# A change to a kernel

A Trainium2 kernel in Tile for eight cores. Each change is traced through the code before it is run; then its result is given, and at the end why.

## The inputs

From the reference program:

~~~python
D_MODEL = 2048
BATCH = 1
SEQ = 256
DEPTH = 2
N_MIXERS = 2
EPS = 1e-6
DA_HEADS = 8
DA_HEAD_DIM = 128
DA_V_DIM = 2 * DA_HEAD_DIM
DA_QK_WIDTH = DA_HEADS * 2 * DA_HEAD_DIM
DA_V_WIDTH = DA_HEADS * DA_V_DIM
ROPE_THETA = 500000.0
ROPE_DIM = DA_HEAD_DIM // 4
Q_BLOCK = 128
SSM_D_INNER = 2 * D_MODEL
SSM_HEAD_DIM = 64
SSM_HEADS = SSM_D_INNER // SSM_HEAD_DIM
SSM_GROUPS = 8
SSM_HPG = SSM_HEADS // SSM_GROUPS
SSM_D_STATE = 128
SSM_CONV = 4
SSM_CHUNK = 128
SSM_CONV_DIM = SSM_D_INNER + 2 * SSM_GROUPS * SSM_D_STATE
SSM_IN_DIM = SSM_D_INNER + SSM_CONV_DIM + SSM_HEADS
D_FF = 4 * D_MODEL
N_ATTN_LAYERS = (DEPTH + 1) // 2
N_SSM_LAYERS = DEPTH // 2
kernel_name = "hybrid_diffattn_mamba2_sqrelu"
_drawn_inputs = setup_float32
def setup_float32(seed: int = 0) -> dict:
    key = jax.random.key(0)
    ks = jax.random.split(key, 20)
    f32 = jnp.float32
    nrm = lambda k, shape, scale: jax.random.normal(k, shape, f32) * scale
    dt0 = jnp.exp(jax.random.uniform(ks[11], (N_SSM_LAYERS, SSM_HEADS), f32, math.log(1e-3), math.log(1e-1)))
    return {
        "x": nrm(ks[0], (BATCH, SEQ, D_MODEL), 1.0),
        "mixer_norm": 1.0 + nrm(ks[1], (DEPTH, D_MODEL), 0.02),
        "mlp_norm": 1.0 + nrm(ks[2], (DEPTH, D_MODEL), 0.02),
        "attn_w_qkv": nrm(ks[3], (N_ATTN_LAYERS, D_MODEL, 2 * DA_QK_WIDTH + DA_V_WIDTH), D_MODEL ** -0.5),
        "attn_q_norm": 1.0 + nrm(ks[4], (N_ATTN_LAYERS, DA_HEAD_DIM), 0.02),
        "attn_k_norm": 1.0 + nrm(ks[5], (N_ATTN_LAYERS, DA_HEAD_DIM), 0.02),
        "attn_lambda": nrm(ks[6], (N_ATTN_LAYERS, 4, DA_HEAD_DIM), 0.1),
        "attn_subln": 1.0 + nrm(ks[7], (N_ATTN_LAYERS, DA_V_DIM), 0.02),
        "attn_w_o": nrm(ks[8], (N_ATTN_LAYERS, DA_V_WIDTH, D_MODEL), DA_V_WIDTH ** -0.5),
        "ssm_w_in": nrm(ks[9], (N_SSM_LAYERS, D_MODEL, SSM_IN_DIM), D_MODEL ** -0.5),
        "ssm_conv_w": nrm(ks[10], (N_SSM_LAYERS, SSM_CONV, SSM_CONV_DIM), SSM_CONV ** -0.5),
        "ssm_conv_b": nrm(ks[12], (N_SSM_LAYERS, SSM_CONV_DIM), 0.02),
        "ssm_dt_bias": dt0 + jnp.log(-jnp.expm1(-dt0)),
        "ssm_a_log": jnp.log(jax.random.uniform(ks[13], (N_SSM_LAYERS, SSM_HEADS), f32, 1.0, 16.0)),
        "ssm_d": 1.0 + nrm(ks[14], (N_SSM_LAYERS, SSM_HEADS), 0.02),
        "ssm_norm": 1.0 + nrm(ks[15], (N_SSM_LAYERS, SSM_D_INNER), 0.02),
        "ssm_w_out": nrm(ks[16], (N_SSM_LAYERS, SSM_D_INNER, D_MODEL), SSM_D_INNER ** -0.5),
        "mlp_w1": nrm(ks[17], (DEPTH, D_MODEL, D_FF), D_MODEL ** -0.5),
        "mlp_w2": nrm(ks[18], (DEPTH, D_FF, D_MODEL), D_FF ** -0.5),
    }
def setup_float32(seed=0):
    import zlib
    import numpy as np
    out = dict(_drawn_inputs(seed))
    spreads = {}
    factors = {'attn_q_norm': 3.415,
     'attn_k_norm': 3.028,
     'attn_subln': 3.479,
     'ssm_conv_b': 4.205,
     'ssm_d': 8.0,
     'ssm_norm': 5.602}
    for name, (base, spread) in spreads.items():
        noise = np.random.default_rng([zlib.crc32(name.encode()), seed]).standard_normal(out[name].shape)
        drawn = base * np.exp(spread * noise) if base else spread * noise
        out[name] = __import__('jax').numpy.asarray(drawn.astype(out[name].dtype))
    for name, factor in factors.items():
        out[name] = (out[name] * factor).astype(out[name].dtype)
    return out
def setup_inputs():
    return {k: jnp.asarray(v).astype(jnp.bfloat16) for k, v in setup_float32(0).items()}
~~~

## The kernel

This version passes the check below. Parts that the changes do not touch are left out, as marked.

~~~python
import math
import ml_dtypes
import numpy as np
import concourse.bass as bass
from concourse import mybir
ALL = ("core_a", "core_b", "hbm")
BF = mybir.dt.bfloat16
F32 = mybir.dt.float32
ACT = mybir.ActivationFunctionType
ALU = mybir.AluOpType
GROUPS = [list(range(8))]
EPS = 1e-6
NEG = -1.0e30
LAM0 = 0.8 - 0.6 * math.exp(0.0)
# ... lines 15 to 25 left out
def _consts():
    i = np.arange(128)
    ident = np.eye(128)
# ... lines 29 to 33 left out
    ones = np.ones((128, 128))
    cb = np.concatenate([ident, tri, mask_kq, mask_qk, inv_d, ones, sel], axis=1)
# ... lines 36 to 38 left out
    cs = np.concatenate([c, c, -s, s], axis=1).reshape(2, 128, 64).transpose(1, 0, 2).reshape(128, 128)
    return cb.astype(ml_dtypes.bfloat16), np.ascontiguousarray(cs).astype(np.float32)
def kernel(tc, ins, outs):
    nc = tc.nc
    cb_np, cs_np = _consts()
    cb_d = nc.inline_tensor(cb_np, name="kconst_b")
    cs_d = nc.inline_tensor(cs_np, name="kconst_f")
    sync_info = mybir.DependencyInfo(mybir.DependencyClass.Sync, mybir.DependencyReason.DATA)
    with (
        tc.sbuf_pool(name="const", bufs=1) as cp,
        tc.sbuf_pool(name="wts", bufs=1) as wp,
        tc.sbuf_pool(name="act", bufs=2) as ap_,
        tc.psum_pool(name="pfill", bufs=3) as pfill,
        tc.psum_pool(name="pmm", bufs=3) as pmm,
        tc.psum_pool(name="paux", bufs=2) as paux,
        tc.manual_schedule(engines={mybir.EngineType.PE, mybir.EngineType.DVE, mybir.EngineType.Activation}),
# ... lines 55 to 62 stand in the diff
            clock[0] += ns
            while True:
                due = [e for e in pending if e[0] <= clock[0]]
                if not due:
                    return
                e = min(due, key=lambda e: e[0])
                pending.remove(e)
                e[1]()
        def later(ns, fn):
            e = [clock[0] + ns, fn]
            pending.append(e)
            return e
        def force(e):
            if e in pending:
                pending.remove(e)
                e[1]()
        def co(ns, gen):
            def step():
                w = next(gen, None)
                if w is not None:
                    later(w, step)
            later(ns, step)
# ... lines 85 to 89 left out
        def drive(gen):
            for ns in gen:
                tick(ns)
        def take(gen, ns):
            while ns > 0:
                w = next(gen, None)
                if w is None:
                    return
                ns -= w
                tick(w)
        def chain(*gens):
            for g in gens:
                yield from g() if callable(g) else g
# ... lines 103 to 117 stand in the diff
        def wload(out, in_, paced=True):
            d = nc.sync.dma_start(out=out, in_=in_)
            if paced and len(wloads) >= 3:
                tc.add_manual_dep(d.ins, wloads[-3].ins.name, sync_info, reason="pace")
            wloads.append(d)
        def kp(ap):
            return ap.rearrange("(k p) f -> p k f", p=128)
        wqk = wp.tile([128, 16, 512], BF, name="wqk", tag="wz")
        wv = wp.tile([128, 16, 256], BF, name="wv", tag="wv")
        wq_d = kp(ins["attn_w_qkv"][0])
        for kg in range(4):
# ... lines 129 to 167 stand in the diff
            (2, ins["ssm_norm"][0].rearrange("(c p) -> c p", p=128), 4),
            (6, cw[:, bass.ds(gpid * 128 + 4096, 128)], 4),
            (10, cw[:, bass.ds(gpid * 128 + 5120, 128)], 4),
        ):
# ... lines 172 to 189 stand in the diff
        def load_mlp(l):
            w1[l] = wp.tile([128, 16, 1024], BF, name="w1")
            w2[l] = wp.tile([128, 8, 2048], BF, name="w2")
            d1, d2 = kp(ins["mlp_w1"][l]), kp(ins["mlp_w2"][l])
            for f in range(4):
                for kg in range(4):
                    ks = slice(4 * kg, 4 * kg + 4)
# ... lines 197 to 205 left out
        for _ in range(6):
            nc.tensor.matmul(wps[:], lhsT=warm[:], rhs=warm[:].unsqueeze(1).broadcast_to([128, 4, 128]), start=True, stop=True)
        nc.vector.memset(eps_t[:], EPS)
        xbc = cp.tile([128, 6, 259], BF, name="xbc")
        nc.vector.memset(xbc[:, :, 0:3], 0.0)
        identf = cp.tile([128, 128], F32, name="identf")
        nc.vector.tensor_copy(identf[:], ident)
        vec = cp.tile([128, 128], F32, name="vec")
        vps = aux_tile((128, 32), BF)
        nc.tensor.transpose(vps[:], vrows[:], ident[:32, :32])
        nc.vector.tensor_copy(vec[:, 0:32], vps[:])
        def vcol(key, c=0):
            return vec[:, vidx[key] + c:vidx[key] + c + 1]
        def rsqrt_act(out, in_, scale):
            nc.scalar.activation(out, in_, ACT.Ln, bias=eps_t[:out.shape[0]], scale=scale)
# ... lines 221 to 234 stand in the diff
                c = 4 * g + j
                nc.tensor.transpose(tp[:, j], xt[h][:, 128 * c:128 * c + 128], ident)
        def x_gain(h, g, tp):
            gain = vec[:, vidx[("mix", 0)] + 4 * g:vidx[("mix", 0)] + 4 * g + 4]
            nc.vector.tensor_tensor(xg[:, 4 * g:4 * g + 4, 128 * h:128 * h + 128], tp[:], gain.unsqueeze(2).broadcast_to([128, 4, 128]), ALU.mult)
        for g in range(4):
# ... lines 241 to 248 stand in the diff
            for k in range(16):
                nc.tensor.matmul(ps_qk[h][:], lhsT=xg[:, k, 128 * h:128 * h + 128], rhs=wqk[:, k], start=k == 0, stop=k == 15)
                yield 263
        vtile = fill_tile()
        def v_gen(h):
            ps_v[h] = vtile[:, 256 * h:256 * h + 256]
            for k in range(16):
                nc.tensor.matmul(ps_v[h], lhsT=xg[:, k, 128 * h:128 * h + 128], rhs=wv[:, k], start=k == 0, stop=k == 15)
                yield 131
        for _ in qk_gen(0):
            pass
        for _ in v_gen(0):
            pass
        gqk = cp.tile([128, 2, 128], F32, name="gqk")
# ... lines 263 to 284 stand in the diff
            for c in range(16):
                nc.tensor.transpose(tp[:, c], x_own[h][:, 128 * c:128 * c + 128], ident[:16, :16])
            h_own[h] = ap_.tile([128, 16, 16], F32, name=f"hown{h}", bufs=2)
            nc.vector.tensor_copy(h_own[h][:], tp[:])
        kT = cp.tile([128, 2, 256], F32, name="kT")
        vt = cp.tile([128, 2, 256], BF, name="vt")
        def attn_pre(h, mid=None):
            ssq = ap_.tile([128, 4], F32, name="ssq")
            sj = ap_.tile([128, 2, 128], F32, name="sj", tag="xw", bufs=1)
            for c in range(4):
                blk = ps_qk[h][:, 128 * c:128 * c + 128]
                nc.scalar.activation(sj[:, c % 2], blk, ACT.Square, accum_out=ssq[:, c:c + 1])
            r4 = ap_.tile([128, 4], F32, name="r4")
            nc.scalar.activation(r4[:], ssq[:], ACT.Ln, bias=eps_t[:], scale=rx2[h][:])
# ... lines 299 to 304 stand in the diff
            nsin = csf[:, h, 32:48].unsqueeze(1).broadcast_to([128, 4, 16])
            psin = csf[:, h, 48:64].unsqueeze(1).broadcast_to([128, 4, 16])
            nc.vector.tensor_tensor(t2[:, :, 0:16], qn[:, :, 16:32], nsin, ALU.mult)
# ... lines 308 to 315 stand in the diff
            return qn, r4
        def attn_v(h):
            nc.scalar.activation(vt[:, h], ps_v[h], ACT.Copy, scale=rx[h][:])
        def nop():
            pass
        def attn_core(h, qr, r4, hooks, res):
# ... lines 322 to 333 stand in the diff
            for c in range(2):
                nc.tensor.matmul(scv[:, c, 0:128 * nk], lhsT=qT[:, c], rhs=kT[:, c, 0:128 * nk], start=True, stop=False, skip_group_check=True)
                nc.tensor.matmul(scv[:, c, 128 * h:128 * h + 128], lhsT=ident, rhs=mask_qk, start=False, stop=True, skip_group_check=True)
            nmax = ap_.tile([128, 2], F32, name="nmax")
            nc.vector.reduce_max(nmax[:], scv[:, :, 0:128 * nk], axis=mybir.AxisListType.X, negate=True)
            nc.vector.tensor_tensor(nmax[:], nmax[:], r4[:, 0:2], ALU.mult)
            pe = ap_.tile([128, 2, 256], F32, name="pexp", tag="b2", bufs=4)
            psm = ap_.tile([128, 2], F32, name="psm")
            for c in range(2):
                nc.scalar.activation(pe[:, c, 0:128 * nk], scv[:, c, 0:128 * nk], ACT.Exp, bias=nmax[:, c:c + 1], scale=r4[:, c:c + 1], accum_out=psm[:, c:c + 1])
# ... lines 344 to 347 left out
            nc.vector.tensor_scalar(rho[:], psm[:, 0:1], rs[:, 1:2], nlam[:], ALU.mult, ALU.mult)
            am = ap_.tile([128, 256], BF, name="am", bufs=1)
            nc.vector.scalar_tensor_tensor(am[:, 0:128 * nk], pe[:, 1, 0:128 * nk], rho[:], pe[:, 0, 0:128 * nk], ALU.mult, ALU.add)
            r02 = ap_.tile([128, 1], F32, name="r02")
            nc.vector.tensor_scalar(r02[:], rs[:, 0:1], rs[:, 0:1], 1.0 / 256, ALU.mult, ALU.mult)
            hook("pre_aT")
            tp2 = aux_tile((128, 2, 128), BF)
            for j in range(nk):
                nc.tensor.transpose(tp2[:, j], am[:, 128 * j:128 * j + 128], ident)
# ... lines 357 to 371 stand in the diff
                for v in range(2):
                    nc.tensor.matmul(sp[:], lhsT=osq[:, v], rhs=ones[:, 0:1], start=v == 0, stop=v == 1)
                rr = ap_.tile([128, 1], F32, name="rr")
                nc.scalar.activation(rr[:], sp[:], ACT.Ln, bias=eps_t[:], scale=r02[:])
                nc.scalar.activation(rr[:], rr[:], ACT.Exp, scale=-0.5)
                nc.vector.tensor_scalar_mul(rr[:], rr[:], rs[:, 0:1])
                return rr[:]
            yield from tok_out(res, [oT[:, k] for k in range(2)], lambda k: wo[:, k], rr_fn)
        def tok_out(res, lts, wv_, scale_fn=None):
            send = ap_.tile([128, 2048], BF, name="send")
            n = len(lts)
            scale = None
            for j in range(4):
                ps = mm_tile()
# ... lines 386 to 390 left out
                dst = send[:, 512 * j:512 * j + 512]
# ... lines 392 to 398 left out
        class Exchange:
            def __init__(self, h, out_name="g", out_shape=(128, 8, 256), tag="g"):
                self.h = h
                self.recv = ap_.tile([128, 2048], BF, name="recv")
                self.g = ap_.tile(list(out_shape), BF, name=out_name, tag=tag)
                self.cm = tc.collective(replica_groups=GROUPS, shared_outs=[self.recv[:], self.g[:]], sems=2, stream=f"s{h}")
                self.cc = self.cm.__enter__()
            def a2a(self, send):
                s = self.cc.sems[0]
                inc = self.cc.remote_dma_broadcast_einops(self.recv[:], send[:], remote_sem=s, rearrange="R (S t) d -> S (R t) d")
                self.cc.wait_inc(s, inc, acquire=[self.recv[:]])
                return self.recv
            def ag(self, own, repeat):
                s = self.cc.sems[1]
                inc = self.cc.remote_dma_broadcast_einops(self.g[:], own, remote_sem=s, repeat=repeat)
                self.cc.wait_inc(s, inc, acquire=[self.g[:]])
                self.cm.__exit__(None, None, None)
            def ag_norm(self, hb):
# ... lines 417 to 429 stand in the diff
        def mean_sq(sq):
            ms = aux_tile((128, 16))
            for c in range(16):
                nc.tensor.matmul(ms[:], lhsT=inv_d, rhs=sq[:, c], start=c == 0, stop=c == 15)
            return ms
        def gain3(gkey):
            return vec[:, vidx[gkey]:vidx[gkey] + 16].unsqueeze(2).broadcast_to([128, 16, 16])
        def gather_mix(ex, gkey, res):
            h = ex.h
            hn_own, sq = own_sum(h, ex.recv)
# ... lines 440 to 446 left out
            hb = ap_.tile([128, 16, 16], BF, name="hb", bufs=1)
# ... lines 448 to 450 left out
        def gather_mlp(ex, gkey, res):
            h = ex.h
            hn_own, sq = own_sum(h, ex.recv)
            hb = ap_.tile([128, 16, 16], BF, name="hb", bufs=1)
            nc.vector.tensor_tensor(hb[:], hn_own[:], gain3(gkey), ALU.mult)
            res["g"] = ex.ag_norm(hb)
            yield 1100
            ms = mean_sq(sq)
            r2 = ap_.tile([128, 16], F32, name="rstd")
            nc.vector.tensor_scalar_add(r2[:], ms[:], EPS)
            nc.vector.reciprocal(r2[:], r2[:])
            sr = ap_.tile([128, 16], BF, name=f"selr{h}")
            nc.vector.tensor_tensor(sr[:], r2[:], sel, ALU.mult)
            selr[h] = sr[:]
        def mlp_up(l, g, res):
            hT = []
            for f2 in range(2):
                ps = mm_tile()
# ... lines 469 to 479 left out
        def mlp_down(l, res):
            yield from tok_out(res, res["hT"], lambda k: w2[l][:, k])
        qkB = qk_gen(1)
        def qk_b(n):
            for _ in range(n):
                next(qkB, None)
# ... lines 486 to 489 left out
        def xe(g):
            x_gain(1, g, tpx[g])
        qrA, r4A = attn_pre(0)
        attn_v(0)
# ... lines 494 to 522 stand in the diff
        def b_mid():
            for _ in range(12):
                next(vB)
            next(gatA)
        qrB, r4B = attn_pre(1, b_mid)
        drive(vB)
        attn_v(1)
        upA = mlp_up(0, rA["g"], rA)
        wz = wp.tile([128, 16, 512], BF, name="wz", tag="wz")
        wxs = wp.tile([128, 16, 512], BF, name="wxs")
        wbc = wp.tile([128, 16, 256], BF, name="wbc", tag="wbc")
# ... lines 534 to 550 left out
        exB = Exchange(1)
# ... lines 552 to 559 left out
        diag = wp.tile([128, 28, 128], BF, name="diag", tag="wv")
# ... lines 561 to 571 left out
        exA = Exchange(0)
        exA.a2a(rA["send"])
        xA, xB = {}, {}
        co(3800, gather_mix(exA, ("mix", 1), xA))
        drive(mlp_up(0, rB["g"], rB))
        settle()
        drive(mlp_down(0, rB))
        exB = Exchange(1)
        exB.a2a(rB["send"])
        def fm_gen(ps, wt, g, cs):
            for j, c in enumerate(cs):
# ... lines 583 to 595 stand in the diff
            return o, later(1500, last)
        def conv(h, cs):
# ... lines 598 to 606 stand in the diff
        def ssm_in(h, g, res):
            pr = fill_tile()
            for k in range(16):
                nc.tensor.matmul(pr[0:8, 0:128], lhsT=wdt[:, k], rhs=g[:, k], start=k == 0, stop=k == 15)
                yield 66
            dr = ap_.tile([8, 128], F32, name="dr", bufs=1)
            nc.vector.tensor_copy(dr[:], pr[0:8, 0:128])
            pbc = fill_tile()
            yield from fm_gen(pbc, wbc, g, (0, 1))
# ... lines 616 to 635 left out
            pa = aux_tile((128, 2, 8))
            nc.tensor.matmul(pa[:, 0], lhsT=tri, rhs=dtA[:], start=True, stop=True)
            if h == 0:
                nc.tensor.matmul(pa[:, 1], lhsT=ones, rhs=dtA[:], start=True, stop=True)
            na = ap_.tile([128, 8], F32, name="na")
            nc.vector.tensor_scalar_mul(na[:], pa[:, 0], -1.0)
            if h == 0:
                res["de"] = ap_.tile([128, 8], F32, name="de")
                nc.vector.tensor_tensor(res["de"][:], pa[:, 1], na[:], ALU.add)
# ... lines 645 to 651 stand in the diff
            mT = ap_.tile([128, 8, 128], BF, name="mT", tag="b2", bufs=4)
            pbs = []
            for g2 in range(2):
                pb = mm_tile()
                pbs.append(pb)
                for j in range(4):
                    hh = 4 * g2 + j
                    nc.tensor.matmul(pb[:, 128 * j:128 * j + 128], lhsT=dtA[:, hh:hh + 1].broadcast_to([128, 128]), rhs=tri, start=j == 0, stop=False, skip_group_check=True)
                nc.tensor.matmul(pb[:].rearrange("p (a b) -> p a b", a=4), lhsT=ident, rhs=mask_kq.unsqueeze(1).broadcast_to([128, 4, 128]), start=False, stop=True, skip_group_check=True)
                yield 530
            if h == 0:
                nc.scalar.activation(res["de"][:], res["de"][:], ACT.Exp)
            def dec_fn(g2):
                for j in range(4):
# ... lines 666 to 672 stand in the diff
            xs2 = fm_gen(px2, wxs, g, (2, 3))
            for _ in range(14):
                yield next(xs2)
            force(bl)
            pcb = aux_tile((128, 128))
            nc.tensor.matmul(pcb[:], lhsT=bT, rhs=cT, start=True, stop=True)
            cbT = ap_.tile([128, 128], BF, name="cbT", bufs=1)
            nc.scalar.copy(cbT[:], pcb[:])
            if h == 0:
                btp = aux_tile((128, 128), BF)
                nc.tensor.transpose(btp[:], bT, ident)
                res["bt"] = ap_.tile([128, 128], BF, name="bt", bufs=1)
                nc.scalar.copy(res["bt"][:], btp[:])
            yield from xs2
            nc.vector.tensor_copy(xcols(2, h), px2[:, 0:256].rearrange("p (c t) -> p c t", c=2))
            force(x0l)
            def m_fn():
                for g2 in range(2):
                    nc.vector.tensor_tensor(mT[:, 4 * g2:4 * g2 + 4], dec[:, 4 * g2:4 * g2 + 4], cbT[:].unsqueeze(1).broadcast_to([128, 4, 128]), ALU.mult)
# ... lines 692 to 714 stand in the diff
                for c in range(2):
                    nc.tensor.transpose(xtp[:, c], xs[i][:, c], ident)
                d = dt[:, 4 * i:4 * i + 4].unsqueeze(2).broadcast_to([128, 4, 64])
                nc.vector.tensor_tensor(xdt[:, 4 * i:4 * i + 4], xtp[:].rearrange("p c (b q) -> p (c b) q", b=2), d, ALU.mult)
                if h == 0:
                    de = res["de"][:, 4 * i:4 * i + 4].unsqueeze(2).broadcast_to([128, 4, 64])
                    nc.vector.tensor_tensor(xw[:, 4 * i:4 * i + 4], xdt[:, 4 * i:4 * i + 4], de, ALU.mult)
            xdt_half(0)
            yield 300
# ... lines 724 to 734 left out
            py = mm_tile()
            for c in range(4):
                dst = py[:, 128 * c:128 * c + 128]
                nc.tensor.matmul(dst, lhsT=diag[:, 24 + c], rhs=xs[c // 2][:, c % 2], start=True, stop=False, skip_group_check=True)
                if h == 1:
                    nc.tensor.matmul(dst, lhsT=yo[:, 2 * c:2 * c + 2].rearrange("p a b -> p (a b)"), rhs=ident, start=False, stop=False, skip_group_check=True)
                for b in range(2):
                    hh = 2 * c + b
                    nc.tensor.matmul(py[64 * b:64 * b + 64, 128 * c:128 * c + 128], lhsT=xdt[:, hh], rhs=mT[:, hh], start=False, stop=True, skip_group_check=True)
            if h == 0:
                pst = mm_tile()
                nc.tensor.matmul(pst[:], lhsT=res["bt"][:], rhs=xw[:].rearrange("p a b -> p (a b)"), start=True, stop=True)
                st = ap_.tile([128, 512], BF, name="st", bufs=1)
# ... lines 748 to 764 stand in the diff
            yg, ysq = done["y"]
            def rg_fn():
                pss = aux_tile((128, 1))
                for c in range(4):
                    nc.tensor.matmul(pss[:], lhsT=ysq[:, c], rhs=ones[:, 0:1], start=c == 0, stop=c == 3)
                rg = ap_.tile([128, 1], F32, name="rg")
                rsqrt_act(rg[:], pss[:], 1.0 / 512)
                return rg[:]
            yield from tok_out(out, [yg[c // 2][:, c % 2] for c in range(4)], lambda k: wout[k // 2][:, k % 2], rg_fn)
# ... lines 774 to 780 left out
        rA, rB = {}, {}
        exA = Exchange(0)
        zA = chain(ssm_z(0, gA, inA, 0), ssm_z(0, gA, inA, 1))
        take(zA, 600)
        co(0, ssm_core(0, inA, yA))
        drive(zA)
        drive(ssm_in(1, gB, inB))
        z0B = ssm_z(1, gB, inB, 0)
        take(z0B, 600)
        co(0, ssm_core(1, inB, yB))
        drive(z0B)
        while "y" not in yA:
# ... lines 793 to 804 stand in the diff
        co(1000, gather_mlp(exB, ("mlp", 1), rB))
        drive(mlp_down(1, rA))
        settle()
# ... lines 808 to 833 stand in the diff
~~~

## The check

Each version is built for the chip and then run in the instruction-level simulator with its race detector on. The run must end, and the outputs must be finite and agree with the reference within bounds. A version can fail by a data race, a semaphore race, a deadlock, NaN or inf, wrong values, a read of memory that it has not written, or a refusal by the build. The simulator fills memory that was never written with NaN and refuses most reads of bytes that still belong to an earlier tile. Tile gives a tile its slot at its first write; tiles of one tag take their slots in the order in which the code first writes them, while other ready work may be reordered; a deadlock over slots is found when the kernel is built.

## Change 1, to the kernel above

~~~diff
--- before.py
+++ after.py
@@ -55,8 +55,8 @@
     ):
         def mm_tile(shape=(128, 512), dt=F32):
             return pmm.tile(list(shape), dt, name="mm")
-        def fill_tile():
-            return pfill.tile([128, 512], F32, name="fl")
+        def fill_tile(shape=(128, 512), dt=F32):
+            return pfill.tile(list(shape), dt, name="fl")
         clock = [0.0]
         pending = []
         def tick(ns):
@@ -103,15 +103,18 @@
         def aux_tile(shape=(128, 512), dt=F32):
             return paux.tile(list(shape), dt, name="aux")
         cb = cp.tile([128, cb_np.shape[1]], BF, name="cb")
-        nc.scalar.dma_start(out=cb[:, 0:128], in_=cb_d[:, 0:128])
         ident, tri, mask_kq, mask_qk, inv_d, ones = [cb[:, 128 * j:128 * j + 128] for j in range(6)]
         sel = cb[:, 768:784]
         x_d = ins["x"][0]
         xt = [ap_.tile([128, 2048], BF, name=f"xt{h}", tag="g") for h in range(2)]
-        def load_x(h):
+        def load_x(h, engs):
             for j in range(2):
-                nc.sync.dma_start(out=xt[h][:, 1024 * j:1024 * j + 1024], in_=x_d[128 * h:128 * h + 128, 1024 * j:1024 * j + 1024])
-        load_x(0)
+                engs[j].dma_start(out=xt[h][:, 1024 * j:1024 * j + 1024], in_=x_d[128 * h:128 * h + 128, 1024 * j:1024 * j + 1024])
+        vrows = cp.tile([32, 128], BF, name="vrows")
+        nc.scalar.dma_start(out=vrows[:], in_=ins["mixer_norm"].rearrange("l (c p) -> (l c) p", p=128))
+        nc.scalar.dma_start(out=cb[:, 0:128], in_=cb_d[:, 0:128])
+        load_x(0, (nc.sync, nc.scalar))
+        nc.scalar.preload_act_table_set("natural_log_exp_and_others")
         pid = nc.sync.partition_id()
         gpid = nc.gpsimd.partition_id()
         wloads = []
@@ -129,39 +132,26 @@
             ks = slice(4 * kg, 4 * kg + 4)
             for j in range(2):
                 wload(wqk[:, ks, 256 * j:256 * j + 256], wq_d[:, ks, bass.ds(pid * 256 + 2048 * j, 256)], paced=False)
+        csf = cp.tile([128, 2, 64], F32, name="csf")
+        nc.sync.dma_start(out=csf[:], in_=cs_d[:, :].rearrange("p (h c) -> p h c", h=2))
+        bcv = cp.tile([128, 6, 128], BF, name="bcv")
+        nc.sync.dma_start(out=bcv[:, 0], in_=ins["attn_q_norm"][0].partition_broadcast(128))
+        nc.sync.dma_start(out=bcv[:, 1], in_=ins["attn_k_norm"][0].partition_broadcast(128))
         for kg in range(4):
             ks = slice(4 * kg, 4 * kg + 4)
             wload(wv[:, ks], wq_d[:, ks, bass.ds(pid * 256 + 4096, 256)], paced=False)
-        load_x(1)
+        load_x(1, (nc.sync, nc.sync))
+        nc.sync.dma_start(out=bcv[:, 2:6], in_=ins["attn_lambda"][0].rearrange("a b -> (a b)").partition_broadcast(128).rearrange("p (a b) -> p a b", a=4))
         nc.sync.dma_start(out=cb[:, 128:], in_=cb_d[:, 128:])
         wo = wp.tile([128, 2, 2048], BF, name="wo", tag="wo")
         wo_d = kp(ins["attn_w_o"][0])
         for k in range(2):
             for j in range(2):
                 wload(wo[:, k, 1024 * j:1024 * j + 1024], wo_d[:, k, 1024 * j:1024 * j + 1024])
-        csf = cp.tile([128, 2, 64], F32, name="csf")
-        nc.gpsimd.dma_start(out=csf[:], in_=cs_d[:, :].rearrange("p (h c) -> p h c", h=2))
-        bcv = cp.tile([128, 6, 128], BF, name="bcv")
-        nc.gpsimd.dma_start(out=bcv[:, 0], in_=ins["attn_q_norm"][0].partition_broadcast(128))
-        nc.gpsimd.dma_start(out=bcv[:, 1], in_=ins["attn_k_norm"][0].partition_broadcast(128))
-        vrows = cp.tile([32, 128], BF, name="vrows")
+        vidx = {("mix", 0): 0, ("mix", 1): 16, ("mlp", 0): 32, ("mlp", 1): 48}
         vrowsm = ap_.tile([32, 128], BF, name="vrowsm", tag="cbT", bufs=1)
-        r0 = 0
-        vidx = {}
-        def vload(key, src, rows, eng, split=None):
-            nonlocal r0
-            eng.dma_start(out=(vrowsm if r0 else vrows)[:], in_=src)
-            vidx[key] = r0
-            r0 += rows
-        vload("mix", ins["mixer_norm"].rearrange("l (c p) -> (l c) p", p=128), 32, nc.scalar)
-        vload("mlp", ins["mlp_norm"].rearrange("l (c p) -> (l c) p", p=128), 32, nc.scalar)
-        for l in range(2):
-            vidx[("mix", l)] = vidx["mix"] + 16 * l
-            vidx[("mlp", l)] = vidx["mlp"] + 16 * l
-        nc.scalar.preload_act_table_set("natural_log_exp_and_others")
-        nc.gpsimd.dma_start(out=bcv[:, 2:6], in_=ins["attn_lambda"][0].rearrange("a b -> (a b)").partition_broadcast(128).rearrange("p (a b) -> p a b", a=4))
-        vrows2 = cp.tile([32, 128], BF, name="vrows2")
-        vload2 = []
+        nc.gpsimd.dma_start(out=vrowsm[:], in_=ins["mlp_norm"].rearrange("l (c p) -> (l c) p", p=128))
+        vrows2 = cp.tile([36, 128], BF, name="vrows2")
         cw = ins["ssm_conv_w"][0]
         for r, src, rows in (
             (0, ins["attn_subln"][0].rearrange("(c p) -> c p", p=128), 2),
@@ -172,18 +162,18 @@
             nc.gpsimd.dma_start(out=vrows2[r:r + rows, :], in_=src)
         for t in range(4):
             nc.gpsimd.dma_start(out=vrows2[14 + 4 * t:18 + 4 * t, :], in_=cw[t, bass.ds(gpid * 512, 512)].rearrange("(c p) -> c p", p=128))
-        vidx.update({"subln": 64, "snorm": 66, "cwB": 70, "cwC": 74, "cw": 78})
-        cbias = cp.tile([1, 6, 128], BF, name="cbias")
         cbd = ins["ssm_conv_b"]
-        nc.gpsimd.dma_start(out=cbias[:, 0:4], in_=cbd[:, bass.ds(gpid * 512, 512)].rearrange("o (c p) -> o c p", p=128))
-        nc.gpsimd.dma_start(out=cbias[:, 4:5], in_=cbd[:, bass.ds(gpid * 128 + 4096, 128)].rearrange("o (c p) -> o c p", p=128))
-        nc.gpsimd.dma_start(out=cbias[:, 5:6], in_=cbd[:, bass.ds(gpid * 128 + 5120, 128)].rearrange("o (c p) -> o c p", p=128))
+        nc.gpsimd.dma_start(out=vrows2[30:34, :], in_=cbd[0, bass.ds(gpid * 512, 512)].rearrange("(c p) -> c p", p=128))
+        nc.gpsimd.dma_start(out=vrows2[34:35, :], in_=cbd[:, bass.ds(gpid * 128 + 4096, 128)])
+        nc.gpsimd.dma_start(out=vrows2[35:36, :], in_=cbd[:, bass.ds(gpid * 128 + 5120, 128)])
+        vidx.update({"subln": 64, "snorm": 66, "cwB": 70, "cwC": 74, "cw": 78, "cbias": 94})
         ssmv = cp.tile([128, 3, 8], BF, name="ssmv")
         for j, key in enumerate(("ssm_dt_bias", "ssm_a_log", "ssm_d")):
             nc.gpsimd.dma_start(out=ssmv[:, j], in_=ins[key][0].partition_broadcast(128))
-        x_own = [ap_.tile([16, 2048], BF, name=f"xown{h}", tag="send") for h in range(2)]
+        x_own_t = wp.tile([16, 2, 2048], BF, name="xown", tag="wxs")
+        x_own = [x_own_t[:, h] for h in range(2)]
         for h in range(2):
-            nc.gpsimd.dma_start(out=x_own[h][:], in_=x_d[bass.ds(gpid * 16 + 128 * h, 16), :])
+            nc.gpsimd.dma_start(out=x_own[h], in_=x_d[bass.ds(gpid * 16 + 128 * h, 16), :])
         xg = wp.tile([128, 16, 256], BF, name="xg", tag="wbc")
         w1 = [None, None]
         w2 = [None, None]
@@ -221,14 +211,16 @@
             nc.scalar.activation(out, out, ACT.Exp, scale=-0.5)
         rx = [None, None]
         rx2 = [None, None]
-        def x_prep(h):
-            junk = ap_.tile([128, 2048], BF, name="junk", tag="recv")
-            ss = ap_.tile([128, 1], F32, name=f"ssx{h}", bufs=1)
-            nc.scalar.activation(junk[:], xt[h][:], ACT.Square, accum_out=ss[:])
-            rx[h] = ap_.tile([128, 1], F32, name=f"rx{h}", bufs=1)
-            rsqrt_act(rx[h][:], ss[:], 1.0 / 2048)
+        ssx = [cp.tile([128, 2], F32, name=f"ssx{h}") for h in range(2)]
+        def x_prep(h, j):
+            junk = ap_.tile([128, 1024], BF, name="junk", tag="recv")
+            nc.scalar.activation(junk[:], xt[h][:, 1024 * j:1024 * j + 1024], ACT.Square, accum_out=ssx[h][:, j:j + 1])
         def x_prep2(h):
-            rx2[h] = ap_.tile([128, 1], F32, name=f"rx2{h}", bufs=1)
+            rx[h] = cp.tile([128, 1], F32, name=f"rx{h}")
+            nc.vector.tensor_tensor(rx[h][:], ssx[h][:, 0:1], ssx[h][:, 1:2], ALU.add)
+            rsqrt_act(rx[h][:], rx[h][:], 1.0 / 2048)
+        def x_prep3(h):
+            rx2[h] = cp.tile([128, 1], F32, name=f"rx2{h}")
             nc.vector.tensor_scalar(rx2[h][:], rx[h][:], rx[h][:], 1.0 / 128, ALU.mult, ALU.mult)
         def x_transpose(h, g, tp):
             for j in range(4):
@@ -241,8 +233,10 @@
             tp = (mm_tile if g % 2 else aux_tile)((128, 4, 128), BF)
             x_transpose(0, g, tp)
             x_gain(0, g, tp)
-        x_prep(0)
+        x_prep(0, 0)
+        x_prep(0, 1)
         x_prep2(0)
+        x_prep3(0)
         ps_qk, ps_v = [None, None], [None, None]
         def qk_gen(h):
             ps_qk[h] = fill_tile()
@@ -263,22 +257,23 @@
         nc.vector.tensor_scalar_mul(gqk[:, 0], bcv[:, 0], 128 ** -0.5)
         nc.vector.tensor_copy(gqk[:, 1], bcv[:, 1])
         lsum = cp.tile([128, 2], F32, name="lsum")
-        ljunk = ap_.tile([128, 128], F32, name="ljunk", tag="t1", bufs=1)
-        for c in range(2):
-            nc.vector.scalar_tensor_tensor(ljunk[:], bcv[:, 2 + 2 * c], 1.0, bcv[:, 3 + 2 * c], ALU.mult, ALU.mult, accum_out=lsum[:, c:c + 1])
         lexp = cp.tile([128, 2], F32, name="lexp")
-        nc.scalar.activation(lexp[:], lsum[:], ACT.Exp)
         nlam = cp.tile([128, 1], F32, name="nlam")
-        nc.vector.tensor_tensor(nlam[:], lexp[:, 1:2], lexp[:, 0:1], ALU.subtract)
-        nc.vector.tensor_scalar_add(nlam[:], nlam[:], -LAM0)
+        def lam_a():
+            ljunk = ap_.tile([128, 128], F32, name="ljunk", tag="t1", bufs=1)
+            for c in range(2):
+                nc.vector.scalar_tensor_tensor(ljunk[:], bcv[:, 2 + 2 * c], 1.0, bcv[:, 3 + 2 * c], ALU.mult, ALU.mult, accum_out=lsum[:, c:c + 1])
+            nc.scalar.activation(lexp[:], lsum[:], ACT.Exp)
+        def lam_b():
+            nc.vector.tensor_tensor(nlam[:], lexp[:, 1:2], lexp[:, 0:1], ALU.subtract)
+            nc.vector.tensor_scalar_add(nlam[:], nlam[:], -LAM0)
         sgain = cp.tile([128, 2], F32, name="sgain")
         h_own = [None, None]
         def vec_rest():
-            vp = aux_tile((128, 64), BF)
-            nc.tensor.transpose(vp[:, 0:30], vrows2[0:30, :], ident[:30, :30])
-            nc.tensor.transpose(vp[:, 32:64], vrowsm[:], ident[:32, :32])
-            nc.vector.tensor_copy(vec[:, 64:94], vp[:, 0:30])
-            nc.vector.tensor_copy(vec[:, 32:64], vp[:, 32:64])
+            vp = aux_tile((128, 68), BF)
+            nc.tensor.transpose(vp[:, 0:32], vrowsm[:], ident[:32, :32])
+            nc.tensor.transpose(vp[:, 32:68], vrows2[:], ident[:36, :36])
+            nc.vector.tensor_copy(vec[:, 32:100], vp[:])
             nc.vector.tensor_scalar_mul(sgain[:], vec[:, vidx["subln"]:vidx["subln"] + 2], 1.0 - LAM0)
         def own_residual(h):
             tp = aux_tile((128, 16, 16), BF)
@@ -299,6 +294,8 @@
             nc.scalar.activation(r4[:], r4[:], ACT.Exp, scale=-0.5)
             qn = ap_.tile([128, 4, 128], F32, name="qn", tag="b2", bufs=4)
             nc.vector.tensor_tensor(qn[:].rearrange("p (a c) b -> p a c b", a=2), ps_qk[h][:].rearrange("p (a c b) -> p a c b", a=2, c=2), gqk[:].unsqueeze(2).broadcast_to([128, 2, 2, 128]), ALU.mult)
+            if mid is not None:
+                mid()
             t1 = ap_.tile([128, 4, 32], F32, name="t1", bufs=1)
             t2 = ap_.tile([128, 4, 32], F32, name="t2", bufs=1)
             cosb = csf[:, h, 0:32].unsqueeze(1).broadcast_to([128, 4, 32])
@@ -308,8 +305,6 @@
             nc.vector.tensor_tensor(t2[:, :, 16:32], qn[:, :, 0:16], psin, ALU.mult)
             nc.vector.tensor_tensor(t1[:], qn[:, :, 0:32], cosb, ALU.mult)
             nc.vector.tensor_tensor(qn[:, :, 0:32], t1[:], t2[:], ALU.add)
-            if mid is not None:
-                mid()
             nc.vector.tensor_scalar_mul(r4[:], r4[:], rx[h][:])
             for c in range(2, 4):
                 nc.vector.tensor_scalar_mul(qn[:, c], qn[:, c], r4[:, c:c + 1])
@@ -322,12 +317,14 @@
             hook = lambda name: hooks.get(name, nop)()
             yield 0
             nk = h + 1
-            tp = aux_tile((128, 4, 128))
-            for c in range(4):
-                nc.tensor.transpose(tp[:, c], qr[:, c], identf[:])
+            tq, tk = aux_tile((128, 2, 128)), aux_tile((128, 2, 128))
+            for c in range(2):
+                nc.tensor.transpose(tq[:, c], qr[:, c], identf[:])
+            for c in range(2):
+                nc.tensor.transpose(tk[:, c], qr[:, 2 + c], identf[:])
             qT = ap_.tile([128, 2, 128], F32, name="qT", bufs=1)
-            nc.vector.tensor_copy(qT[:], tp[:, 0:2])
-            nc.scalar.copy(kT[:, :, 128 * h:128 * h + 128], tp[:, 2:4])
+            nc.vector.tensor_copy(qT[:], tq[:])
+            nc.scalar.copy(kT[:, :, 128 * h:128 * h + 128], tk[:])
             hook("pre_scores")
             sc = mm_tile()
             scv = sc[:].rearrange("p (c k) -> p c k", c=2)
@@ -357,15 +354,15 @@
             aT = ap_.tile([128, 2, 128], BF, name="aT", bufs=1)
             nc.vector.tensor_copy(aT[:, 0:nk], tp2[:, 0:nk])
             hook("pre_o")
-            op = aux_tile((128, 2, 128))
+            op = [aux_tile((128, 128)) for _ in range(2)]
             for v in range(2):
                 for j in range(nk):
-                    nc.tensor.matmul(op[:, v], lhsT=vt[:, j, 128 * v:128 * v + 128], rhs=aT[:, j], start=j == 0, stop=j == nk - 1)
+                    nc.tensor.matmul(op[v][:], lhsT=vt[:, j, 128 * v:128 * v + 128], rhs=aT[:, j], start=j == 0, stop=j == nk - 1)
             oT = ap_.tile([128, 2, 128], BF, name="oT")
+            osq = ap_.tile([128, 2, 128], BF, name="osq", bufs=1)
             for v in range(2):
-                nc.vector.tensor_scalar_mul(oT[:, v], op[:, v], sgain[:, v:v + 1])
-            osq = ap_.tile([128, 2, 128], BF, name="osq", bufs=1)
-            nc.scalar.activation(osq[:], op[:], ACT.Square)
+                nc.vector.tensor_scalar_mul(oT[:, v], op[v][:], sgain[:, v:v + 1])
+                nc.scalar.activation(osq[:, 1 - v], op[1 - v][:], ACT.Square)
             hook("pre_out")
             def rr_fn():
                 sp = aux_tile((128, 1))
@@ -417,13 +414,15 @@
                 self.ag(hb[:].rearrange("p c t -> p (c t)"), "R p c -> S p R c")
                 return self.g[:].rearrange("p r (c t) -> p c r t", c=16)
         selr = [sel, sel]
-        def own_sum(h, recv):
+        def own_sum(h, recv, square=True):
             ps = aux_tile((128, 16, 16))
             for c in range(16):
                 nc.tensor.matmul(ps[:, c], lhsT=recv[:, 128 * c:128 * c + 128], rhs=selr[h], start=True, stop=True)
             hn_own = ap_.tile([128, 16, 16], F32, name=f"hown{h}", bufs=2)
             nc.vector.tensor_tensor(hn_own[:], ps[:], h_own[h][:], ALU.add)
             h_own[h] = hn_own
+            if not square:
+                return hn_own, None
             sq = ap_.tile([128, 16, 16], BF, name="sq", bufs=1)
             nc.scalar.activation(sq[:], hn_own[:], ACT.Square)
             return hn_own, sq
@@ -494,29 +493,30 @@
         def a_pre_scores():
             xb(0)
             xb(1)
+            x_prep(1, 0)
             xe(0)
+            lam_a()
         def a_exp():
-            x_prep(1)
+            x_prep(1, 1)
             xe(1)
+            lam_b()
             qk_b(4)
             vec_rest()
         def a_pre_aT():
             xb(2)
             xb(3)
-            xe(2)
             qk_b(3)
         def a_pre_o():
-            xe(3)
-            qk_b(2)
-        def a_pre_out():
-            own_residual(0)
-            own_residual(1)
-            x_prep2(1)
+            xe(2)
             qk_b(2)
         exA = Exchange(0)
         rA, rB = {}, {}
-        drive(attn_core(0, qrA, r4A, {"pre_scores": a_pre_scores, "exp": a_exp, "pre_aT": a_pre_aT, "pre_o": a_pre_o, "pre_out": a_pre_out}, rA))
+        drive(attn_core(0, qrA, r4A, {"pre_scores": a_pre_scores, "exp": a_exp, "pre_aT": a_pre_aT, "pre_o": a_pre_o, "pre_out": lambda: xe(3)}, rA))
         exA.a2a(rA["send"])
+        x_prep2(1)
+        x_prep3(1)
+        own_residual(0)
+        own_residual(1)
         qk_b(16)
         vB = v_gen(1)
         gatA = gather_mlp(exA, ("mlp", 0), rA)
@@ -583,13 +583,21 @@
                 for k in range(16):
                     nc.tensor.matmul(ps[:, 128 * j:128 * j + 128], lhsT=wt[:, k, 128 * c:128 * c + 128], rhs=g[:, k], start=k == 0, stop=k == 15)
                     yield 66
-        def silu(ps, name, bufs=2):
-            w = ap_.tile([128, 256], F32, name="sw", bufs=3)
-            nc.vector.tensor_scalar_max(w[:], ps, -40.0)
-            e = ap_.tile([128, 256], F32, name="se", bufs=3)
+        def silu_in(w, ps, cs):
+            if cs is None:
+                nc.vector.tensor_scalar_max(w[:], ps, -40.0)
+            else:
+                for j, c in enumerate(cs):
+                    nc.vector.tensor_scalar(w[:, 128 * j:128 * j + 128], ps[:, 128 * j:128 * j + 128], vcol("cbias", c), -40.0, ALU.add, ALU.max)
+        def sigmoid(e, w):
             nc.scalar.activation(e[:], w[:], ACT.Exp, scale=-1.0)
             nc.scalar.activation(e[:], e[:], ACT.Ln, bias=1.0)
             nc.scalar.activation(e[:], e[:], ACT.Exp, scale=-1.0)
+        def silu(ps, cs, name, bufs=2):
+            w = ap_.tile([128, 256], F32, name="sw", bufs=2)
+            silu_in(w, ps, cs)
+            e = ap_.tile([128, 256], F32, name="se", bufs=2)
+            sigmoid(e, w)
             o = ap_.tile([128, 2, 128], BF, name=name, bufs=bufs)
             def last():
                 nc.vector.tensor_tensor(o[:].rearrange("p a b -> p (a b)"), w[:], e[:], ALU.mult)
@@ -598,9 +606,8 @@
             ps = mm_tile()
             for j, c in enumerate(cs):
                 dst = ps[:, 128 * j:128 * j + 128]
-                nc.tensor.matmul(dst, lhsT=cbias[:, c], rhs=ones[0:1, :], start=True, stop=False)
                 for t in range(4):
-                    nc.tensor.matmul(dst, lhsT=diag[:, 4 * c + t], rhs=xbc[:, c, t + 128 * h:t + 128 * h + 128], start=False, stop=t == 3)
+                    nc.tensor.matmul(dst, lhsT=diag[:, 4 * c + t], rhs=xbc[:, c, t + 128 * h:t + 128 * h + 128], start=t == 0, stop=t == 3)
             return ps[:, 0:256]
         def xcols(c, h):
             return xbc[:, c:c + 2, 3 + 128 * h:131 + 128 * h]
@@ -645,7 +652,7 @@
             else:
                 res["ea"] = ap_.tile([128, 8], F32, name="ea")
                 nc.scalar.activation(res["ea"][:], pa[:, 0], ACT.Exp)
-            res["b"], bl = silu(conv(h, (4, 5)), "bcT")
+            res["b"], bl = silu(conv(h, (4, 5)), (4, 5), "bcT")
             yield 660
             bT, cT = res["b"][:, 0], res["b"][:, 1]
             dec = ap_.tile([128, 8, 128], BF, name="dec", tag="b2", bufs=4)
@@ -666,7 +673,7 @@
                     hh = 4 * g2 + j
                     nc.scalar.activation(dec[:, hh], pbs[g2][:, 128 * j:128 * j + 128], ACT.Exp, bias=na[:, hh:hh + 1])
             dec_fn(0)
-            res["x0"], x0l = silu(conv(h, (0, 1)), "xs0")
+            res["x0"], x0l = silu(conv(h, (0, 1)), (0, 1), "xs0")
             yield 660
             dec_fn(1)
             px2 = fill_tile()
@@ -692,23 +699,20 @@
             res["m"] = m_fn
             res["mT"] = mT
         def ssm_z(h, g, res, i):
-            gn = vec[:, vidx["snorm"]:vidx["snorm"] + 4]
             pz = fill_tile()
             yield from fm_gen(pz, wz, g, (2 * i, 2 * i + 1))
-            zs, l = silu(pz[:, 0:256], f"zs{i}", 1)
-            def last():
-                force(l)
-                zg = ap_.tile([128, 2, 128], BF, name=f"zg{i}", bufs=1)
-                nc.vector.tensor_tensor(zg[:], zs[:], gn[:, 2 * i:2 * i + 2].unsqueeze(2).broadcast_to([128, 2, 128]), ALU.mult)
-                res[f"z{i}"] = (zs, zg)
-            res[f"zl{i}"] = later(1550, last)
+            w = ap_.tile([128, 256], F32, name=f"zw{i}", bufs=1)
+            silu_in(w, pz[:, 0:256], None)
+            e = ap_.tile([128, 256], F32, name=f"ze{i}", bufs=1)
+            sigmoid(e, w)
+            res[f"z{i}"] = (w, e, clock[0] + 1600)
         state = [None]
         def ssm_core(h, res, done):
             dt, mT = res["dt"], res["mT"]
             bT, cT = res["b"][:, 0], res["b"][:, 1]
             xdt = ap_.tile([128, 8, 64], BF, name="xdt", bufs=1)
             xw = ap_.tile([128, 8, 64], BF, name="xw", bufs=1) if h == 0 else None
-            res["x1"], x1l = silu(conv(h, (2, 3)), "xs1")
+            res["x1"], x1l = silu(conv(h, (2, 3)), (2, 3), "xs1")
             xs = [res["x0"], res["x1"]]
             def xdt_half(i):
                 xtp = aux_tile((128, 2, 128), BF)
@@ -748,17 +752,25 @@
                 nc.scalar.copy(st[:], pst[:])
                 state[0] = st
             yield 700
-            while not ("zl0" in res and "zl1" in res):
-                yield 500
-            yg, ysq = [], ap_.tile([128, 4, 128], BF, name="ysq", bufs=1)
-            pyv = py[:].rearrange("p (i c t) -> p i c t", i=2, c=2)
+            gn = vec[:, vidx["snorm"]:vidx["snorm"] + 4]
+            ysq = ap_.tile([128, 4, 128], BF, name="ysq", bufs=1)
+            yg, tg = [], []
+            as3 = lambda t: t[:].rearrange("p (c t) -> p c t", c=2)
             for i in range(2):
-                force(res[f"zl{i}"])
+                while f"z{i}" not in res:
+                    yield 200
+                w, e, _ = res[f"z{i}"]
+                nc.vector.tensor_tensor(w[:], py[:, 256 * i:256 * i + 256], w[:], ALU.mult)
+                t = ap_.tile([128, 2, 128], F32, name=f"tg{i}", bufs=1)
+                nc.vector.tensor_tensor(t[:], as3(w), gn[:, 2 * i:2 * i + 2].unsqueeze(2).broadcast_to([128, 2, 128]), ALU.mult)
+                tg.append(t)
+            for i in range(2):
+                yield max(0, res[f"z{i}"][2] - clock[0])
                 y = ap_.tile([128, 2, 128], BF, name=f"yg{i}", bufs=1)
-                nc.vector.tensor_tensor(y[:], pyv[:, i], res[f"z{i}"][1][:], ALU.mult)
+                nc.vector.tensor_tensor(y[:], tg[i][:], as3(res[f"z{i}"][1]), ALU.mult)
                 yg.append(y)
             for i in range(2):
-                nc.vector.tensor_tensor(ysq[:, 2 * i:2 * i + 2], pyv[:, i], res[f"z{i}"][0][:], ALU.mult)
+                nc.vector.tensor_tensor(ysq[:, 2 * i:2 * i + 2], as3(res[f"z{i}"][0]), as3(res[f"z{i}"][1]), ALU.mult)
             nc.scalar.activation(ysq[:], ysq[:], ACT.Square)
             done["y"] = (yg, ysq)
         def ssm_out(done, out):
@@ -793,12 +805,12 @@
             tick(100)
         drive(ssm_out(yA, rA))
         exA.a2a(rA["send"])
+        co(3400, gather_mlp(exA, ("mlp", 1), rA))
         drive(ssm_z(1, gB, inB, 1))
         while "y" not in yB:
             tick(100)
         drive(ssm_out(yB, rB))
         settle()
-        drive(gather_mlp(exA, ("mlp", 1), rA))
         exB = Exchange(1)
         exB.a2a(rB["send"])
         drive(mlp_up(1, rA["g"], rA))
@@ -808,26 +820,73 @@
         exA = Exchange(0, "full", (128, 2048))
         exA.a2a(rA["send"])
         drive(mlp_up(1, rB["g"], rB))
-        def finish(ex):
-            h, recv = ex.h, ex.recv
+        def store(h, full, cs):
+            nc.sync.dma_start(out=outs[0][0, 128 * h:128 * h + 128, cs], in_=full[:, cs])
+        def residual_bf(h):
             hb = ap_.tile([128, 16, 16], BF, name="hb", bufs=1)
             nc.vector.tensor_copy(hb[:], h_own[h][:])
+            return hb
+        def finish_a():
+            own_sum(0, exA.recv, square=False)
+            hb = residual_bf(0)
+            yield 1000
             fo = ap_.tile([16, 2048], BF, name="fo", tag="send")
-            for j in range(4):
+            for j in range(2):
+                tp = fill_tile((16, 8, 128), BF)
+                for c in range(8):
+                    nc.tensor.transpose(tp[:, c], hb[:, 8 * j + c], ident)
+                (nc.vector.tensor_copy if j else nc.scalar.copy)(fo[:, 1024 * j:1024 * j + 1024], tp[:].rearrange("p a b -> p (a b)"))
+            exA.ag(fo[:], "R t d -> S (R t) d")
+            store(0, exA.g, slice(0, 2048))
+        co(1500, finish_a())
+        hT = rB["hT"]
+        send = ap_.tile([128, 2048], BF, name="send")
+        recv = ap_.tile([128, 2048], BF, name="recv")
+        full = ap_.tile([128, 2048], BF, name="full", tag="g")
+        fo = wp.tile([16, 2048], BF, name="fo", tag="wz")
+        pieces = (slice(0, 1536), slice(1536, 2048))
+        def down_b(js):
+            for j in js:
                 ps = mm_tile()
-                for c in range(4):
-                    nc.tensor.matmul(ps[0:16, 128 * c:128 * c + 128], lhsT=hb[:, 4 * j + c], rhs=ident, start=c == 0, stop=False, skip_group_check=True)
-                nc.tensor.matmul(ps[0:16], lhsT=selr[h], rhs=recv[:, 512 * j:512 * j + 512], start=False, stop=True, skip_group_check=True)
-                if j % 2:
-                    nc.vector.tensor_copy(fo[:, 512 * j:512 * j + 512], ps[0:16])
+                for k in range(8):
+                    nc.tensor.matmul(ps[:], lhsT=hT[k], rhs=w2[1][:, k, 512 * j:512 * j + 512], start=k == 0, stop=k == 7)
+                    yield 263
+                if j == 3:
+                    nc.scalar.copy(send[:, 1536:1792], ps[:, 0:256])
+                    nc.vector.tensor_copy(send[:, 1792:2048], ps[:, 256:512])
+                elif j % 2 == 0:
+                    nc.scalar.copy(send[:, 512 * j:512 * j + 512], ps[:])
                 else:
-                    nc.scalar.copy(fo[:, 512 * j:512 * j + 512], ps[0:16])
-            ex.ag(fo[:], "R t d -> S (R t) d")
-            nc.sync.dma_start(out=outs[0][0, 128 * h:128 * h + 128, :], in_=ex.g[:])
-            yield 0
-        co(1500, finish(exA))
-        drive(mlp_down(1, rB))
+                    nc.vector.tensor_copy(send[:, 512 * j:512 * j + 512], ps[:])
+        drive(down_b((0, 1)))
         settle()
-        exB = Exchange(1, "full", (128, 2048))
-        exB.a2a(rB["send"])
-        drive(finish(exB))
+        hb = residual_bf(1)
+        pso = []
+        for j in range(4):
+            ps = fill_tile((16, 512)) if j < 3 else aux_tile((16, 512))
+            for c in range(4):
+                nc.tensor.matmul(ps[:, 128 * c:128 * c + 128], lhsT=hb[:, 4 * j + c], rhs=ident, start=c == 0, stop=False, skip_group_check=True)
+            pso.append(ps)
+        cm = tc.collective(replica_groups=GROUPS, shared_outs=[recv[:], full[:]], sems=4, stream="s1")
+        cc = cm.__enter__()
+        def a2a_piece(i):
+            cs = pieces[i]
+            inc = cc.remote_dma_broadcast_einops(recv[:, cs], send[:, cs], remote_sem=cc.sems[i], rearrange="R (S t) d -> S (R t) d")
+            cc.wait_inc(cc.sems[i], inc, acquire=[recv[:, cs]])
+        def finish_piece(i):
+            cs = pieces[i]
+            for j in ((0, 1, 2), (3,))[i]:
+                c0 = 512 * j
+                nc.tensor.matmul(pso[j][:], lhsT=selr[1], rhs=recv[:, c0:c0 + 512], start=False, stop=True, skip_group_check=True)
+                (nc.vector.tensor_copy if j == 1 else nc.scalar.copy)(fo[:, c0:c0 + 512], pso[j][:])
+            inc = cc.remote_dma_broadcast_einops(full[:, cs], fo[:, cs], remote_sem=cc.sems[2 + i], repeat="R t d -> S (R t) d")
+            cc.wait_inc(cc.sems[2 + i], inc, acquire=[full[:, cs]])
+        drive(down_b((2,)))
+        a2a_piece(0)
+        drive(down_b((3,)))
+        a2a_piece(1)
+        finish_piece(0)
+        finish_piece(1)
+        cm.__exit__(None, None, None)
+        for i in range(2):
+            store(1, full, pieces[i])
~~~

### Trace

1. The diff in order.
 - `fill_tile` takes a shape.
 - The start-up loads (`vrows`, `csf`, `bcv`, `xt`) change queue.
 - `vrows2` grows to 36 rows; the conv bias moves from `cbias` into `vec[:, 94:100]`.
 - `x_own` moves from tag `send` to `wxs`.
 - `x_prep` is split in halves; `rx`, `rx2` and `ssx` move to `cp`.
 - The lambda work moves into hooks.
 - `vec_rest` writes 68 columns.
 - `mid()` runs earlier.
 - `tp` becomes `tq`, `tk`; `op` becomes two aux tiles.
 - `own_sum` gains `square`.
 - The hooks of attention A are reshuffled.
 - `silu` adds the bias on VectorE and its tags drop to 2 bufs; `conv` loses a matmul.
 - `ssm_z` leaves `zw`, `ze`; the end of `ssm_core` is rewritten.
 - `gather_mlp(exA)` becomes a `co`.
 - The tail is rewritten, with the last exchange in two pieces on 4 semaphores.

2. Vector rows. Who writes `vec[:, 94:100]`? `vrows2` rows: 0-1 subln, 2-5 snorm, 6-9, 10-13, 14-29 conv weights, 30-33, 34, 35 bias: all 36 are loaded. `vp[:, 32:68]` takes the 36 and `vp[:, 0:32]` takes `vrowsm`. The copy to `vec[:, 32:100]` puts mlp at 32, subln at 64, and row 30 at 94. `vcol("cbias", c)`, c = 0..5, is channels 0-3, then B, then C, the old order. Widths are even and starts 4-byte aligned, so the transpose pairing named by the Trainium skill's PSUM page does no harm.

3. Conv. Without the bias matmul, `start=t == 0` opens each 128-column group and t = 3 ends it. Column j = 1 starts after j = 0 is finished, so clearing the bank's bits costs nothing. `silu_in` then does max(conv + bias, -40), with an fp32 [128,1] scalar and one PSUM tensor input. Same value as before.

4. `x_prep`. Halves write `ssx[h][:, 0:1]` and `[:, 1:2]`; `x_prep2` adds both before Ln. For h = 1 the halves are emitted in `pre_scores` and `exp`, and `x_prep2(1)`, `x_prep3(1)` after `exA.a2a`, ahead of `attn_pre(1)`, which reads `rx2[1]`. For h = 0 all precede `attn_pre(0)`. Closed.

5. Lambda. `lam_a` in `pre_scores`, `lam_b` in `exp`, read by `rho`. The line calling `hook("exp")` is left out, somewhere in the unseen lines between `pe` and `rho`; `vec_rest` in the same hook feeds `sgain` later. `ljunk` on `t1` (bufs 1) follows the last read of A's `t1`, so no slot cycle.

6. Aux slots in attention A (2 banks). `tq`, `tk` fill both and are copied out at once. `vp` is read at once. Now `pre_aT` emits `xb(2)`, `xb(3)`; `tp2` follows; `xe(2)` is in `pre_o`; `op` takes two aux tiles; `xe(3)` comes after them. Could `tpx` hold aux slots? The body of `xb` is left out. If g = 3 were in aux, `op[1]` would wait for `xe(3)`, which stands later on VectorE than reads of `op`: a cycle. With the alternation the h = 0 loop prints, g = 2 is aux and g = 3 is mm: aux holds `tpx[2]`, `tp2`, both read before `op[0]`, `op[1]`; mm holds `tpx[3]` beside `sc`, at most three. With all mm it also fits. The printed lines show no cycle; this stays the unsettled place.

7. The qk steps in the hooks: k = 0-3 after `xe(0)`; k = 4-6 after `xe(1)`; k = 7, 8 after `xe(2)`; k = 12-15 in `qk_b(16)`, after `xe(3)`. Every slice of `xg` is written ahead of its read.

8. `osq`. v = 0: VectorE reads `op[0]`, ScalarE reads `op[1]`; v = 1 swapped. Two banks, and Tile orders the VectorE and ScalarE reads of one `op` tile anyway. `osq[:, 0]` and `osq[:, 1]` are both written.

9. `x_own` in `wxs`: 8 KiB inside a 16 KiB slot. The later `wxs` load waits for `own_residual`, emitted before it and depending only on the gpsimd loads. `h_own` is set ahead of `b_mid`, whose `next(gatA)` reads it. The earlier `mid()` uses nothing of `t1`.

10. `sw`, `se` with 2 bufs. Can a third `silu` be emitted while two `last` are pending? In `ssm_in`, bcT then xs0 are the two; `force(bl)` and `force(x0l)` precede the end. xs1 is emitted by `ssm_core` afterwards. A's xs1 ends 1500 after its start near 600 of `zA`, which runs about 4224, so it is gone before `ssm_in(1)`. The z tiles no longer use the tags. Two suffice.

11. `ssm_z` and the core end. `w` becomes y·z in place; the sigmoid's Exp read of `w` was emitted earlier, so Tile orders it. `tg` = w·gain, `y` = tg·e, `ysq` = w·e, then Square: the same products as before. `zw0` (bufs 1) is rewritten for h = 1 at the end of `z0B`, after all of `ssm_in(1)`; core A has its z1 at the end of `zA` and needs little more, so its last read comes earlier in VectorE order. `zw1` is rewritten after `ssm_out(yA)`. `py` holds one of three mm banks while `ssm_out(yA)` uses the others in turn.

12. Space: z tiles +4 KiB, `tg` +2, `zs`/`zg` -2, `sw`/`se` -2, `cbias` -1.5: about half a KiB more. The total cannot be formed.

13. `gather_mlp(exA)` as `co(3400)`: its own `a2a` is emitted first; `settle()` ends it before `Exchange(1)` and before `rA["g"]` is read. `hb`, `sq` (bufs 1) are rewritten later by B, a plain wait.

14. Tail A. `own_sum(0)` updates `h_own[0]`; for each of the two `j`, 8 blocks of `hb` go through 8 transposes into [16, 8, 128] bf16, exactly 2 KiB. `fo` on `send` is first written near 2500, after B's `send` near 2104; its slot frees when A's exchange has sent. No cycle.

15. Tail B. `pso` takes 3 fill banks and one aux, all free after `settle()`. c = 0 has `start=True`, the others overwrite cleared columns, and the `selr` matmul adds over all 512. `send[:, 0:1536]` is written by j = 0, 1, 2 before piece 0, the rest by j = 3 before piece 1. Each transfer has its own semaphore of 4, so no wait can be met by another's increments. Pieces of `recv`, `full` and `fo` are disjoint and the stores follow the exit. `recv` and `full` reuse slots last read by B's gather and `mlp_up(1, rB["g"])`, both emitted earlier. j = 3's two copies share a bank; Tile serialises them.

16. Nothing printed fails. The riskiest access is the pair `op[0]`, `op[1]` in aux with `xe(3)` after them; the printed alternation, with `xe(2)` in `pre_o`, closes it if `xb` follows it. A slot deadlock there is the main alternative. The forecast is a pass.

Verdict before the run: it passes the check (chance of passing: 72 in 100).

### Result

The version passed the check.

## Why change 1 passed

A near version deadlocked:

~~~text
concourse.bass_interp.DeadlockException: Deadlock detected!
Tile mm_443 (needed by I-444, InstMatmult from kernel.py::383) is waiting for a slot of tag 'mm' (without tag= or offset=, a tile's tag is its name) of pool 'pmm' (bufs=3); all of that tag's slots are held by mm_402, mm_428, mm_439.
Tile send_427 (needed by I-438, InstActivation from kernel.py::389) is waiting for a slot of tag 'send' (without tag= or offset=, a tile's tag is its name) of pool 'act' (bufs=2); all of that tag's slots are held by xown0_173, xown1_174.
[cut]
~~~

From that version to this one:

~~~diff
--- before.py
+++ after.py
@@ -171,7 +171,8 @@
         for j, key in enumerate(("ssm_dt_bias", "ssm_a_log", "ssm_d")):
             nc.gpsimd.dma_start(out=ssmv[:, j], in_=ins[key][0].partition_broadcast(128))
-        x_own = [ap_.tile([16, 2048], BF, name=f"xown{h}", tag="send") for h in range(2)]
+        x_own_t = wp.tile([16, 2, 2048], BF, name="xown", tag="wxs")
+        x_own = [x_own_t[:, h] for h in range(2)]
         for h in range(2):
-            nc.gpsimd.dma_start(out=x_own[h][:], in_=x_d[bass.ds(gpid * 16 + 128 * h, 16), :])
+            nc.gpsimd.dma_start(out=x_own[h], in_=x_d[bass.ds(gpid * 16 + 128 * h, 16), :])
         xg = wp.tile([128, 16, 256], BF, name="xg", tag="wbc")
         w1 = [None, None]
@@ -511,7 +512,6 @@
         exA = Exchange(0)
         rA, rB = {}, {}
-        drive(attn_core(0, qrA, r4A, {"pre_scores": a_pre_scores, "exp": a_exp, "pre_aT": a_pre_aT, "pre_o": a_pre_o}, rA))
+        drive(attn_core(0, qrA, r4A, {"pre_scores": a_pre_scores, "exp": a_exp, "pre_aT": a_pre_aT, "pre_o": a_pre_o, "pre_out": lambda: xe(3)}, rA))
         exA.a2a(rA["send"])
-        xe(3)
         x_prep2(1)
         x_prep3(1)
~~~

The riskiest place is the slot of `send` in attention A. Before change 1, `x_own` shared tag `send` and `own_residual` ran in the `pre_out` hook, ahead of `tok_out`. The change emits `own_residual` after `exA.a2a`. What keeps that legal is `x_own_t = wp.tile([16, 2, 2048], BF, name="xown", tag="wxs")`: `tok_out` finds `send` free, and the `wxs` weights come only later.

The near version kept `tag="send"`. Its message says `send_427` waits while `xown0_173` and `xown1_174` hold both slots. Their last readers are the transposes in `own_residual`, behind all of `tok_out` on TensorE, whose order `manual_schedule` fixes. `mm_443` waits for an mm slot held by `mm_402`, `mm_428`, `mm_439`; the last two are likely the first two output tiles of `tok_out`, not yet copied out for lack of `send`. `mm_402` is probably `tpx[3]`, which the near version reads only in `xe(3)` after `exA.a2a`. The second hunk moves that read ahead of `tok_out`, but alone it would not have broken the cycle: `tok_out` writes four mm tiles into three slots, and none can be copied out without `send`. So the matmul waits for a copy, the copy for `send`, and `send` for transposes queued behind the matmul.

The deciding rule: a tile takes its slot at its first write, as the section on the check says, and keeps it until its last access is done. The build found this cycle, so no program existed.

On a chip. No chip run of this version is shown, and a pass in the simulator leaves that open.

The trace in hindsight. Step 9 decided it, but only in part: it cleared the new `wxs` slot and never asked what staying on `send` would do once `own_residual` follows `tok_out`. Step 9 is false in "depending only on the gpsimd loads": the transposes also read `ident`, loaded by `nc.scalar.dma_start`, and need an aux slot. Step 1 is false in listing `vrows` among the loads that change queue: it is loaded by `nc.scalar` before and after, and it is `vrowsm` that moves, from `nc.scalar` to `nc.gpsimd`. Steps 5, 6, 10 and 13 rest partly on left-out lines (the `exp` hook, the `xb` body, the place that ends `x1l`, `settle`). The pass settles step 6's doubt about a slot cycle for the build.

To carry over. When instructions are moved later on a fixed-order engine, list the slots their operands hold, and check that no tile first written between the old and the new place has to wait for one of those slots.
